# A change to a kernel

A Trainium2 kernel in raw Bass. Each change is traced through the code before it is run; then its result is given, and at the end why.

## The inputs

From the reference program:

~~~python
D_MODEL = 1024
BATCH = 1
SEQ = 2048
DEPTH = 1
DEC_BATCH = 8
DEC_SEQ = 8
PAST_LEN = 16384
PAGE_SIZE = 128
N_MIXERS = 2
SSM_WIDTH = D_MODEL // 2
SSM_GROUP = 16
SSM_GROUPS = SSM_WIDTH // SSM_GROUP
SSM_STATE = 64
SGU_WIDTH = D_MODEL
SGU_HEADS = 8
SGU_HEAD_DIM = SGU_WIDTH // SGU_HEADS
CHUNK = 128
N_EXPERT_GROUPS = 4
EXPERTS_PER_GROUP = 4
N_EXPERTS = N_EXPERT_GROUPS * EXPERTS_PER_GROUP
TOP_K = 2
D_EXPERT = D_MODEL // 4
EPS = 1e-6
kernel_name = "hybrid_s5_sgu_hmoe_step"
_drawn_inputs = setup_inputs
def setup_inputs(seed: int = 0) -> dict:
    key = jax.random.key(seed)
    ks = jax.random.split(key, 32)
    f32 = jnp.float32
    n = jnp.arange(SSM_STATE, dtype=f32)
    return {
        "x_prompt": _normal(ks[0], (BATCH, SEQ, D_MODEL), 1.0),
        "x_sample": _normal(ks[1], (DEC_BATCH, DEC_SEQ, D_MODEL), 1.0),
        "state_ssm_re": _normal(ks[2], (DEC_BATCH, SSM_GROUPS, SSM_STATE), 0.1),
        "state_ssm_im": _normal(ks[3], (DEC_BATCH, SSM_GROUPS, SSM_STATE), 0.1),
        "norm_mix": 1.0 + _normal(ks[4], (DEPTH, D_MODEL), 0.05),
        "norm_ffn": 1.0 + _normal(ks[5], (DEPTH, D_MODEL), 0.05),
        "norm_final": 1.0 + _normal(ks[6], (D_MODEL,), 0.05),
        "ssm_w_in": _normal(ks[7], (D_MODEL, SSM_WIDTH), D_MODEL ** -0.5),
        "ssm_lambda_re": -0.5 + _normal(ks[8], (SSM_GROUPS, SSM_STATE), 0.01),
        "ssm_lambda_im": math.pi * n[None, :] + _normal(ks[9], (SSM_GROUPS, SSM_STATE), 0.01),
        "ssm_log_step": jax.random.uniform(ks[10], (SSM_GROUPS,), f32, math.log(1e-3), math.log(1e-1)),
        "ssm_b_re": _normal(ks[11], (SSM_GROUPS, SSM_STATE, SSM_GROUP), (2 * SSM_GROUP) ** -0.5),
        "ssm_b_im": _normal(ks[12], (SSM_GROUPS, SSM_STATE, SSM_GROUP), (2 * SSM_GROUP) ** -0.5),
        "ssm_c_re": _normal(ks[13], (SSM_GROUPS, SSM_GROUP, SSM_STATE), (2 * SSM_STATE) ** -0.5),
        "ssm_c_im": _normal(ks[14], (SSM_GROUPS, SSM_GROUP, SSM_STATE), (2 * SSM_STATE) ** -0.5),
        "ssm_d": 1.0 + _normal(ks[15], (SSM_GROUPS, SSM_GROUP), 0.1),
        "ssm_w_out": _normal(ks[16], (SSM_WIDTH, 2 * D_MODEL), SSM_WIDTH ** -0.5),
        "sgu_w_in": _normal(ks[17], (D_MODEL, 2 * SGU_WIDTH), D_MODEL ** -0.5),
        "sgu_norm_g": 1.0 + _normal(ks[18], (SGU_WIDTH,), 0.05),
        "sgu_norm_b": _normal(ks[19], (SGU_WIDTH,), 0.02),
        "sgu_w_s": _normal(ks[20], (SGU_HEADS, CHUNK, CHUNK), CHUNK ** -0.5),
        "sgu_b_s": 1.0 + _normal(ks[21], (SGU_HEADS, CHUNK), 0.1),
        "sgu_w_out": _normal(ks[22], (SGU_WIDTH, D_MODEL), SGU_WIDTH ** -0.5),
        "moe_router_group": _normal(ks[23], (DEPTH, D_MODEL, N_EXPERT_GROUPS), D_MODEL ** -0.5),
        "moe_router_expert": _normal(ks[24], (DEPTH, D_MODEL, N_EXPERTS), D_MODEL ** -0.5),
        "moe_w_gate": _normal(ks[25], (DEPTH, N_EXPERTS, D_MODEL, D_EXPERT), D_MODEL ** -0.5),
        "moe_w_up": _normal(ks[26], (DEPTH, N_EXPERTS, D_MODEL, D_EXPERT), D_MODEL ** -0.5),
        "moe_w_down": _normal(ks[27], (DEPTH, N_EXPERTS, D_EXPERT, D_MODEL), D_EXPERT ** -0.5),
    }
def setup_inputs(seed=0):
    import zlib
    import numpy as np
    out = dict(_drawn_inputs(seed))
    spreads = {}
    factors = {}
    for name, (base, spread) in spreads.items():
        noise = np.random.default_rng([zlib.crc32(name.encode()), seed]).standard_normal(out[name].shape)
        drawn = base * np.exp(spread * noise) if base else spread * noise
        out[name] = jnp.asarray(drawn.astype(out[name].dtype))
    for name, factor in factors.items():
        out[name] = (out[name] * factor).astype(out[name].dtype)
    return out
~~~

## The kernel

This version passes the check below. Parts that the changes do not touch are left out, as marked.

~~~python
from contextlib import ExitStack
import concourse.bass as bass
from concourse import mybir
F32 = mybir.dt.float32
I32 = mybir.dt.int32
U32 = mybir.dt.uint32
F32R = mybir.dt.float32r
ALU = mybir.AluOpType
ACT = mybir.ActivationFunctionType
AX = mybir.AxisListType.X
ds = bass.ds
P = 128
D = 1024
SEQ, DECB, DECS = 2048, 8, 8
L = 8
NCH = DECB + SEQ // L
NP_CH = SEQ // L
NT = NCH * L
KD = D // P
W = 512
G, GC, ST = 32, 16, 64
PR = G // 2
CB = W // P
# ... lines 24 to 27 left out
DE = 256
SLOTS = (2 * NT + NE * (P - 1)) // P
EPS = 1e-6
INV_2PI = 0.15915494309189535
ROUND = 12582912.0
PI_HI, PI_MID, PI_LO = 6.28125, 0.0019350051879882812, 3.0199159819e-07
PI_IN = 3.1415925
RSQRT_SEED = 1597463007.0
EW = KD * 2 * DE + (DE // P) * D
CUTS, UP_CUTS = 3, 2
CW = EW // CUTS
PIECES = KD + 1
END = (4, 8, 9)
FULL = 2 * NT // P
GAP = 1024
C_EXP, C_AT, C_NEXT, C_COL = (i * SLOTS for i in range(4))
COLS, REC = NE * TT, 5
TOKEN, SUM_AT, OUT_AT, CW_, ROOT = range(REC)
BATCHES = ((0, 7), (7, 12), (12, 15), (15, TT))
ROUTE_A, POS_AT, ROUTE_B = (8, 13, 15), (10, 15), (10, 15)
# ... lines 48 to 53 stand in the diff
FILLS = 1 + 2 * (G // 4)
K_AT, TURN_AT, E_DVE = 11, 13, 5
RING = 8
AHEAD = 4
BIG = 65536.0
def hybrid_kernel(nc, x_rows, x_first, x_cols, s0, par, bc_in, d_in, gmix, gffn, gfin, w_in, w_out, w_route,
                  w_gu, w_dn, y_out, st_out):
    yD = nc.dram_tensor("y_by_block", (CB, P, 8, NCH), F32, kind="Internal").ap()
    x2D = nc.dram_tensor("x_mid", (NT, D), F32, kind="Internal").ap()
    sumD = nc.dram_tensor("x_sums", (NT, D), F32, kind="Internal").ap()
    tabD = nc.dram_tensor("records", (P * COLS, REC), F32, kind="Internal").ap()
    outer = ExitStack()
    with outer:
        scope = [outer]
        def sb(name, shape, dt=F32):
            return scope[0].enter_context(nc.sbuf_tensor(name, shape, dt))
        def sem(name):
            return outer.enter_context(nc.semaphore(name))
        def cut(ap, n):
            return ap[0:n]
        pbig = outer.enter_context(nc.psum_tensor("pbig", [P, 8, 512], F32))
# ... lines 75 to 91 left out
        U = sb("U", [P, G, NCH])
        FO = sb("FO", [P, 2, PR, DECB + 1])
        mix = ExitStack()
        scope[0] = mix
        E = sb("E", [P, 2, PR, L * GC])
        tabs = sb("tabs", [P, 2224])
        BC = tabs[:, 0:1024].rearrange("p (a r c) -> p a r c", a=4, c=GC)
        BB = tabs[:, 1024:1536].rearrange("p (a r c) -> p a r c", a=2, c=GC)
        PW = tabs[:, 1536:1968].rearrange("p (a l r) -> p a l r", a=3, r=PR)
        PH = tabs[:, 1968:2224].rearrange("p (a l r) -> p a l r", a=2, r=PR)
        WT = sb("WT", [P, 2, PR, NP_CH])
        CL = sb("CL", [P, 2, PR, (L + 1) * GC])
        PAR = sb("PAR", [P, 3, PR])
        s0_sb = sb("s0_sb", [P, 2, PR, DECB])
        d_sb = sb("d_sb", [P, G])
# ... lines 107 to 109 left out
        F0 = sb("F0", [P, 2, PR, DECB])
        asq = sb("asq", [P, TA])
        rin = sb("rin", [P, TA])
        epsc = sb("epsc", [P, 1])
        aonly = ExitStack()
        scope[0] = aonly
        w1L = sb("w1L", [P, KD, W], F32R)
        w1H = sb("w1H", [P, KD, W], F32R)
        xT = [sb(f"xT{b}", [P, KD, P]) for b in range(2)]
        xH = [sb(f"xH{b}", [P, KD, P], F32R) for b in range(2)]
        xL = [sb(f"xL{b}", [P, KD, P], F32R) for b in range(2)]
        us = sb("us", [P, G, L, GC])
        p1 = sb("p1", [P, (L + 1) * PR * GC // 2])
        Kp = sb("Kp", [P, 8, L * GC])
        kd = sb("kd", [P, 8, GC])
        w1 = U[:, :, :].rearrange("p g k -> p (g k)")[:, 0:KD * W].rearrange("p (k c) -> p k c", c=W)
        us8 = WT[0:DECB, :, :, :].rearrange("p a r k -> p (a r k)")[:, 0:L * W].rearrange("p (g j c) -> p g j c", j=L, c=GC)
        AN = Kp[:, :, :].rearrange("p g k -> p (g k)")[:, 0:5 * 9 * PR].rearrange("p (f l r) -> p f l r", f=5, l=9)
        wt_tmp = U[:, 24:G, DECB + HALF:NCH]
        bt8 = low[:, 2 * D:2 * D + 8 * GC].rearrange("p (r c) -> p r c", c=GC)
        bt = [p1[:, k * 8 * GC:(k + 1) * 8 * GC].rearrange("p (r c) -> p r c", c=GC) for k in range(4)]
        aonly.close()
        bonly = ExitStack()
# ... lines 133 to 141 stand in the diff
        cst = ExitStack()
        scope[0] = cst
        w2H, w2L = [None] * 4, [None] * 4
        w2H[2] = sb("w2H2", [P, CB, 512], F32R)
        ysH = [sb("ysH0", [P, CB, P], F32R)]
        ysL = [sb("ysL0", [P, CB, P], F32R)]
        ys = [sb("ys0", [P, CB, P])]
        logit = sb("logit", [P, TT, 20])
        late = sb("late", [P, 2, TT])
        eid = sb("eid", [P, 2, TT])
        place = sb("place", [P, 2, TT])
        high = sb("high", [P, 2, TT])
        tokf = sb("tokf", [P, TT])
        tokB = sb("tokB", [P, TT])
        desc = sb("desc", [P, 4])
        R1 = [sb(f"R1{i}", [P, TT]) for i in range(2)]
        ytail = sb("ytail", [P, 8, NCH])
        w2L[2] = sb("w2L2", [P, CB, 512], F32R)
        w2H[3] = sb("w2H3", [P, CB, 512], F32R)
        w2L[3] = sb("w2L3", [P, CB, 512], F32R)
# ... lines 162 to 168 left out
        xr = [U[:, 24:G, :].rearrange("p g k -> p (g k)")[:, b * D:(b + 1) * D] for b in range(2)]
# ... lines 170 to 198 left out
        WL = sb("WL", [P, 2 * EW], F32R)
        est = ExitStack()
        scope[0] = est
        xg = [sb(f"xg{r}", [P, D]) for r in range(RING)]
        xgH = [sb(f"xgH{b}", [P, KD, P], F32R) for b in range(2)]
        xgL = [sb(f"xgL{b}", [P, KD, P], F32R) for b in range(2)]
        sl = sb("sl", [P, DE])
        hh = [sb(f"hh{b}", [P, DE]) for b in range(2)]
        hTH = [sb(f"hTH{b}", [P, 2, P], F32R) for b in range(2)]
        hTL = [sb(f"hTL{b}", [P, 2, P], F32R) for b in range(2)]
        fo = [sb(f"fo{r}", [P, D]) for r in range(4)]
        ess = sb("ess", [P, 2])
        emean = sb("emean", [P, 2])
        eroot = sb("eroot", [P, 2])
        gap = sb("gap", [P, GAP])
        WH = sb("WH", [P, 2 * EW], F32R)
        WR = sb("WR", [P, EW])
        est.close()
        wst.close()
# ... lines 218 to 224 stand in the diff
            gat0 gat1 gat2 gat3 xgt_done xgt_evac xgt_lo gu_done h_done sl_done ht_done ht_evac hi_split lo_split dn_done dn_evac wts0 wts1 wts2
ag0 ag1 ag2 ag3 as0 as1 as2 as3 os0 os1 os2 os3 acc_sq mean_set root_set fo_done_e ht_hi""".split()
        S = {n: sem(n) for n in names}
        block = outer.enter_context(nc.Block())
        NC = 12
        def early(t, n=2):
            return isinstance(t, int) and t < n
        def used(eng, t):
            return eng.value_load(ctrl[0:1, ds(C_AT + t, 1)], min_val=0, max_val=EW) != SKIP
        def unused(eng, t):
            return eng.value_load(ctrl[0:1, ds(C_AT + t, 1)], min_val=0, max_val=EW) == SKIP
        class Chain:
            def __init__(self, eng, s):
                self.eng, self.s, self.n = eng, s, 0
            def go(self, ins):
                self.n += 1
                ins.then_inc(self.s, 1)
            def __call__(self, ins):
                self.go(ins)
                self.eng.wait_ge(self.s, self.n)
        def a_rows(t):
            return P if t else DECB * L
        @block.sync
        def _(sp):
            def x_load(t):
                b, rows = t % 2, a_rows(t)
                if t >= 2:
                    sp.wait_ge(S["xl_done"], t - 1)
                sp.dma_start(xT[b][:, :, 0:rows], x_cols[t][:, :, 0:rows]).then_inc(S[f"x_in{b}"], 16)
            def row_load(t):
# ... lines 255 to 259 left out
                else:
                    h, j = divmod(t - 1, L)
                    k = j * NCH + DECB + h * HALF
# ... lines 263 to 269 left out
            for dst_, src in ((BC[:, :, :, :], bc_in), (s0_sb[:, :, :, :], s0), (d_sb[:, :], d_in)):
# ... lines 271 to 276 left out
            for t in range(2, TA):
                x_load(t)
                row_load(t)
                if t == 2:
                    sp.wait_ge(S["us_done"], 1)
                    for j in range(L):
                        sp.dma_start(us8[:, :, j, :], us[j * DECB:(j + 1) * DECB, :, L - 1, :]).then_inc(S["us8_in"], 16)
            sp.wait_ge(S["um_done"], TA)
            sp.wait_ge(S["k_full"], G // 8)
            for n in range(G // 8):
                sp.wait_ge(S["t_zero"], n + 1)
# ... lines 288 to 290 left out
            sp.wait_ge(S["tr_done"], FILLS)
            sp.dma_start(w2[:, :, :], w_out).then_inc(S["wout_in"], 16)
            sp.wait_ge(S["sq_done"], TA)
            sp.dma_start(gl_b, gfin.partition_broadcast(P)).then_inc(S["gl_in"], 16)
            for cb in range(CB - 1):
                sp.wait_ge(S["gelu_done"], 8 * (cb + 1))
# ... lines 297 to 302 left out
            for q in range(4):
                sp.wait_ge(S["gelu_done"], 8 * cb + 2 * q + 2)
# ... lines 305 to 313 left out
            sp.wait_ge(S["fo_done"], 2 * PR)
            sp.dma_start(st_out, FO[:, :, :, :]).then_inc(S["st_stored"], 16)
# ... lines 316 to 341 left out
            table = tabD.rearrange("(p c) w -> p c w", p=P)
            sp.dma_start(tab[:, 0:1, :], table[:, 0:1, :]).then_inc(S["tab_first"], 16)
            sp.dma_start(tab[:, 1:COLS, :], table[:, 1:COLS, :]).then_inc(S["tab_ready"], 16)
# ... lines 345 to 352 left out
        def _(pool):
# ... lines 354 to 365 left out
            def cmul(ore, oim, are, aim, bre, bim, ta, tb):
                ch(pool.tensor_tensor(ta, are, bre, ALU.mult))
                ch(pool.tensor_tensor(ore, aim, bim, ALU.mult))
                ch(pool.tensor_tensor(ore, ta, ore, ALU.subtract))
# ... lines 370 to 379 left out
            for h in (slice(0, hp), slice(hp, PR)):
                cre, cim = over_d(BC[:, 2, :, :], h), over_d(BC[:, 3, :, :], h)
                wre, wimn = over_c(PW[:, 0, :, :], h), over_c(PW[:, 2, :, :], h)
                lre, lim = v4(CL[:, 0, h, :]), v4(CL[:, 1, h, :])
# ... lines 384 to 389 left out
                ch(pool.tensor_tensor(lim, ta, lim, ALU.subtract))
# ... lines 391 to 400 left out
            pool.wait_ge(S["tr_done"], 1)
            ch(pool.memset(WT[:, 0, :, 0:1], 1.0))
            ch(pool.memset(WT[:, 1, :, 0:1], 0.0))
            for l in range(8):
                n = 1 << l
                if n == NP_CH // 2:
                    pool.memset(p1[:, 0:1], 0.0).then_inc(S["wt_half"], 1)
                    pool.wait_ge(S["wt_half"], 1)
                h = slice(0, PR if n < NP_CH // 2 else hp)
                m = h.stop
                pre = PH[:, 0, l, h].unsqueeze(2).to_broadcast([P, m, n])
                pim = PH[:, 1, l, h].unsqueeze(2).to_broadcast([P, m, n])
                tl = p1[:, 0:m * n].rearrange("p (r k) -> p r k", k=n)
                cmul(WT[:, 0, h, n:2 * n], WT[:, 1, h, n:2 * n], WT[:, 0, h, 0:n], WT[:, 1, h, 0:n], pre, pim, tl, None)
            pre = PW[:, 0, L, :].unsqueeze(2).to_broadcast([P, PR, DECB])
            pim = PW[:, 1, L, :].unsqueeze(2).to_broadcast([P, PR, DECB])
            cmul(F0[:, 0, :, :], F0[:, 1, :, :], s0_sb[:, 0, :, :], s0_sb[:, 1, :, :], pre, pim,
                 p1[:, 0:PR * DECB].rearrange("p (r k) -> p r k", k=DECB), None)
            pool.memset(p1[:, 0:1], 0.0).then_inc(S["tabs_ready"], 1)
# ... lines 420 to 449 stand in the diff
                b, rows = t % 2, P if t < TF else LAST
                if part == 0:
                    if t == 0:
                        pool.wait_ge(S["y_in"], 16 * (CB - 1) * 8)
                        pool.wait_ge(S["v_done"], PR)
                    if t >= 2:
                        pool.wait_ge(S["ys_lo"], 2 * t - 2)
                    pool.tensor_copy(ys[b][:, 0:CB - 1, 0:rows], yflat[:, 0:CB - 1, t * P:t * P + rows]).then_inc(S["ys_done"], 1)
                else:
                    if t == 0:
                        pool.wait_ge(S["y_tail"], 16 * 8)
                    pool.tensor_copy(ys[b][:, CB - 1, 0:rows], ylast[:, t * P:t * P + rows]).then_inc(S["ys_done"], 1)
            c_copy(0, 0)
            pool.wait_ge(S["y_done"], G)
            pool.iota(desc[:, :], [[-1, 4]], base=4, channel_multiplier=0, allow_small_or_imprecise_dtypes=True).then_inc(S["consts"], 1)
            pool.iota(tokf[:, :], [[P, TT]], base=0, channel_multiplier=1, allow_small_or_imprecise_dtypes=True).then_inc(S["consts"], 1)
            pool.iota(tokB[:, :], [[P, TT]], base=int(BIG), channel_multiplier=1, allow_small_or_imprecise_dtypes=True).then_inc(S["consts"], 1)
            pool.iota(slotc[:, :], [[0, 1]], base=0, channel_multiplier=1, allow_small_or_imprecise_dtypes=True).then_inc(S["consts"], 1)
            def file_rows(t, batch):
# ... lines 469 to 474 left out
            for part in range(2):
                c_copy(1, part)
            ch(pool.memset(tab[:, :, :], 0.0))
            pool.iota(tab[:, :, SUM_AT:OUT_AT + 1].bitcast(U32), [[0, COLS], [0, 2]], base=int(BIG), channel_multiplier=0).then_inc(S["tab_set"], 1)
            for t in range(2, 15):
                for part in range(2):
                    c_copy(t, part)
# ... lines 482 to 484 left out
            for part in range(2):
                c_copy(15, part)
            for t in range(4, 7):
                file_rows(t, 0)
            for part in range(2):
                c_copy(16, part)
# ... lines 491 to 578 left out
        def _(act):
# ... lines 580 to 583 left out
            act.activation(sm[:, 4, :], sm[:, 1, :], ACT.Exp, scale=float(L)).then_inc(S["act_small"], 1)
            def x_hi(t):
                b, rows = t % 2, a_rows(t)
                act.wait_ge(S[f"x_in{b}"], 16 * (t // 2) + 16)
                if t >= 2:
                    act.wait_ge(S["um_done"], t - 1)
                act.activation(xH[b][:, :, 0:rows], xT[b][:, :, 0:rows], ACT.Copy).then_inc(S["xh_done"], 1)
            def x_root(t):
# ... lines 592 to 597 left out
                act.activation(rin[0:rows, t:t + 1], asq[0:rows, t:t + 1], ACT.Sqrt, scale=1.0 / D, bias=epsc[0:rows, :]).then_inc(S["std_done"], 1)
            def w1_hi(k):
                act.wait_ge(S[f"win{k}"], 16)
                act.activation(w1H[:, k, :], w1[:, k, :], ACT.Copy, scale=gm_sb[:, k:k + 1]).then_inc(S["w1_hi"], 1)
            def spread(q):
                act.wait_ge(S["tr_done"], q + 1)
                bank = pbig[:, 4 + q % 4, :]
                if q == 0:
                    act.wait_ge(S["w1_lo"], KD)
                    act.activation(U[:, :, 0:DECB], bank[:, 0:G * DECB].rearrange("p (g k) -> p g k", g=G), ACT.Copy).then_inc(S["ue_act"], 1)
                else:
                    h, f = divmod(q - 1, 8)
                    k = DECB + h * HALF
                    act.activation(U[:, 4 * f:4 * f + 4, k:k + HALF], bank.rearrange("p (g k) -> p g k", g=4), ACT.Copy).then_inc(S["ue_act"], 1)
            def k_out():
                act.wait_ge(S["k_done"], 1)
                for n in range(G // 8):
                    rows = slice(2 * n * GC, (2 * n + 1) * GC)
                    for h in range(2):
                        act.activation(Kp[rows, :, :].rearrange("c (r h) k -> c r h k", h=2)[:, :, h, :],
                                       pbig[rows, 6 + h, :].rearrange("p (g k) -> p g k", g=4), ACT.Copy).then_inc(S["k_evac"], 1)
            def turned(f):
                act.wait_ge(S["et_done"], f + 1)
                act.activation(E[:, :, 2 * f:2 * f + 2, :], pbig[:, 6 + f % 2, :].rearrange("p (a r m) -> p a r m", a=2, r=2), ACT.Copy).then_inc(S["et_evac"], 1)
# ... lines 622 to 634 left out
            for t in range(TA):
                if 1 <= t < TA - 1:
# ... lines 637 to 641 left out
                    for q in range(2, 9, 2):
                        spread(q)
                if t == K_AT:
                    k_out()
                if t >= TURN_AT:
                    turned(2 * (t - TURN_AT))
                    turned(2 * (t - TURN_AT) + 1)
            for q in range(10, FILLS, 2):
                spread(q)
            def b_gelu(r):
                for g in range(2):
                    act.wait_ge(S["y_done"], 2 * r + g + 1)
                    act.activation(U[:, 2 * r + g, :], pbig[:, 4 + 2 * (r % 2) + g, 0:NCH], ACT.Gelu_apprx_tanh).then_inc(S["gelu_done"], 1)
            def w2_hi(n):
                act.activation(w2H[n][:, :, :], w2[:, :, n * 512:(n + 1) * 512], ACT.Copy).then_inc(S["w2_hi"], 1)
            def c_y_hi(t, part):
                b, rows = t % 2, P if t < TF else LAST
                act.wait_ge(S["ys_done"], 2 * t + part + 1)
                if t >= 2 and part == 0:
# ... lines 661 to 668 stand in the diff
            b_gelu(PR - 2)
            act.wait_ge(S["turned_on"], 2 * PR)
            w2_hi(3)
            c_y_hi(0, 0)
            b_gelu(PR - 1)
            act.wait_ge(S["y_done"], G)
            w2_hi(0)
            w2_hi(1)
            def c_gate(t):
                rows = P if t < TF else LAST
                if t >= 1:
                    act.wait_ge(S["x2_done"], t)
                    act.wait_ge(S["ssq_done"], t)
                for n in range(2):
                    act.wait_ge(S["a_done"], 4 * t + 1 + n)
                    act.activation(sg[0:rows, n * 512:(n + 1) * 512], pbig[0:rows, 2 + n, :], ACT.Sigmoid).then_inc(S["sig_done"], 1)
            def c_square(t):
                b, rows = t % 2, P if t < TF else LAST
                act.wait_ge(S["x2_done"], t + 1)
                act.activation(sg[0:rows, :], x2[b][0:rows, :], ACT.Square, accum_out=ssq[0:rows, t:t + 1]).then_inc(S["ssq_done"], 1)
            def c_turned(t):
                rows = P if t < TF else LAST
                for n in range(2):
# ... lines 692 to 694 left out
                    act.activation(xnT[:, 4 * n:4 * n + 4, 0:rows],
                                   pbig[:, 4 + n, :].rearrange("p (a m) -> p a m", a=4)[:, :, 0:rows], ACT.Copy).then_inc(S["xt_evac"], 1)
            def c_routed(t):
# ... lines 698 to 700 left out
                act.activation(logit[0:rows, t, :], pbig[0:rows, 6, 0:20], ACT.Copy,
                               scale=rr[0:rows, t:t + 1]).then_inc(S["rl_evac"], 1)
# ... lines 703 to 708 left out
            def cut_hi(to, c):
                if c < UP_CUTS:
                    for k in range(4 * c, 4 * c + 4):
                        act.activation(WH[:, ds(to + k * 2 * DE, 2 * DE)], WR[:, k * 2 * DE:(k + 1) * 2 * DE], ACT.Copy,
                                       scale=gf_p[:, k:k + 1]).then_inc(S["hi_split"], 1)
                else:
                    act.activation(WH[:, ds(to + c * CW, CW)], WR[:, c * CW:(c + 1) * CW], ACT.Copy).then_inc(S["hi_split"], 1)
            c_y_hi(0, 1)
            for part in range(2):
                c_y_hi(1, part)
            for t in range(TT):
# ... lines 720 to 727 left out
                if t + 2 < TT:
                    for part in range(2):
                        c_y_hi(t + 2, part)
# ... lines 731 to 737 left out
            def e_x(s, b):
                if not early(s):
                    act.wait_ge(S["gu_done"], s - 1)
                for n in range(2):
                    act.wait_ge(S["xgt_done"], 2 * s + n + 1)
                    act.activation(xgH[b][:, 4 * n:4 * n + 4, :], pbig[:, 4 + n, :].rearrange("p (a m) -> p a m", a=4), ACT.Copy).then_inc(S["xgt_evac"], 1)
            def e_silu(s, b):
# ... lines 745 to 747 left out
                act.activation(sl[:, :], pbig[:, 6, 0:DE], ACT.Silu, scale=recs[:, s, ROOT:ROOT + 1]).then_inc(S["sl_done"], 1)
            def e_ht_hi(s, b):
# ... lines 750 to 752 left out
                act.activation(hTH[b][:, :, :], pbig[:, 7, 0:2 * P].rearrange("p (a m) -> p a m", a=2), ACT.Copy).then_inc(S["ht_hi"], 1)
# ... lines 754 to 813 left out
        def _(pe):
            def a_tile(t):
                b, rows = t % 2, a_rows(t)
                pe.wait_ge(S["xh_done"], t + 1)
                pe.wait_ge(S["xl_done"], t + 1)
                if t >= 3:
                    pe.wait_ge(S["us_done"], t - 2)
                for k in range(KD):
# ... lines 822 to 826 left out
                    mm = pe.matmul(out, xL[b][:, k, 0:rows], w1H[:, k, :], start=False, stop=(k == KD - 1))
                mm.then_inc(S["um_done"], 1)
            def a_spread(q):
# ... lines 830 to 834 left out
                if q == 0:
                    pe.wait_ge(S["us8_in"], 16 * L)
                    for g in range(G):
                        mm = pe.transpose(bank[:, g * DECB:(g + 1) * DECB], us8[:, g, :, :].rearrange("p j c -> p (j c)"), ident[0:DECB, 0:DECB])
                else:
# ... lines 840 to 842 left out
                    for n in range(4):
                        g = 4 * f + n
                        mm = pe.transpose(bank[:, n * P:(n + 1) * P], us[:, g, :, :].rearrange("p j c -> p (j c)"), ident[:, :])
                mm.then_inc(S["tr_done"], 1)
            def k_groups():
                pe.wait_ge(S["cl_ready"], 1)
                for q in range(4):
                    for a in range(2):
                        for n in range(G // 8):
                            for h in range(2):
                                r = 4 * n + q
                                mm = pe.matmul(pbig[2 * n * GC:(2 * n + 1) * GC, 6 + h, q * P:(q + 1) * P], BB[h * ST:(h + 1) * ST, a, r, :],
                                               CL[h * ST:(h + 1) * ST, a, r, 0:L * GC], start=(a == 0), stop=(a == 1))
                mm.then_inc(S["k_done"], 1)
            def e_spread(f):
                if f == 0:
                    pe.wait_ge(S["e_pool"], 1)
                    pe.wait_ge(S["e_dve"], 1)
                    pe.wait_ge(S["k_evac"], G // 4)
# ... lines 862 to 864 left out
                for a in range(2):
                    for r in range(2):
                        mm = pe.transpose(bank[:, (2 * a + r) * P:(2 * a + r + 1) * P], E[:, a, 2 * f + r, :], ident[:, :])
                mm.then_inc(S["et_done"], 1)
            pe.wait_ge(S["c_pool"], 1)
            for t in range(TA):
# ... lines 871 to 881 left out
            for q in range(9, FILLS):
                a_spread(q)
            def b_state(r):
                b = r % 2
                if r == 0:
                    pe.wait_ge(S["ue_act"], 5)
                    pe.wait_ge(S["et_evac"], PR // 2)
                if r % 2 == 0:
                    q = 9 + r // 2
                    pe.wait_ge(S["ue_dve" if q % 2 else "ue_act"], q // 2 + 1)
                if r >= 2:
                    pe.wait_ge(S["v_used"], r - 1)
                for a in range(2):
                    for g in range(2):
                        h = g * ST
                        mm = pe.matmul(pbig[h:h + ST, 2 * b + a, 0:NCH], E[:, a, r, h:h + ST], U[:, 2 * r + g, :], start=True, stop=True)
                mm.then_inc(S["v_done"], 1)
            def b_out(r):
                b = r % 2
                if r == 0:
                    pe.wait_ge(S["ue_act"], 9)
# ... lines 903 to 921 stand in the diff
                if r + 2 < PR:
                    b_state(r + 2)
                b_out(r)
            pe.wait_ge(S["v_used"], PR)
            def c_proj(t, ns, ks=range(CB)):
                b, rows = t % 2, P if t < TF else LAST
                for n in ns:
                    if n == 2 or t == 0:
                        pe.wait_ge(S["ys_lo"], 2 * t + 1)
                    if t == 0:
                        pe.wait_ge(S["w2_lo"], (2, 3, 0, 1).index(n) + 1)
                    else:
                        pe.wait_ge(S["sig_done" if n >= 2 else "x2_done"], 2 * t - 3 + n if n >= 2 else t)
                    for k in ks:
                        if k == CB - 1:
                            pe.wait_ge(S["ys_lo"], 2 * t + 2)
                        pe.matmul(pbig[0:rows, n, :], ysH[b][:, k, 0:rows], w2H[n][:, k, :], start=(k == 0), stop=False)
                        pe.matmul(pbig[0:rows, n, :], ysH[b][:, k, 0:rows], w2L[n][:, k, :], start=False, stop=False)
                        mm = pe.matmul(pbig[0:rows, n, :], ysL[b][:, k, 0:rows], w2H[n][:, k, :], start=False, stop=(k == CB - 1))
                    if k == CB - 1:
                        mm.then_inc(S["a_done"], 1)
            def c_turn(t):
                b, rows = t % 2, P if t < TF else LAST
                pe.wait_ge(S["x2_done"], t + 1)
                for n in range(2):
                    if t >= 1:
                        pe.wait_ge(S["xt_evac"], 2 * t - 1 + n)
                    for k in range(4):
                        mm = pe.transpose(pbig[:, 4 + n, k * P:k * P + rows], x2[b][0:rows, (4 * n + k) * P:(4 * n + k + 1) * P],
                                          ident[0:rows, 0:rows])
                    mm.then_inc(S["xt_done"], 1)
            def c_logit(t):
# ... lines 954 to 957 left out
                for k in range(KD):
                    mm = pe.matmul(pbig[0:rows, 6, 0:20], xnT[:, k, 0:rows], wr_sb[:, k, :], start=(k == 0), stop=(k == KD - 1))
                mm.then_inc(S["rl_done"], 1)
# ... lines 961 to 968 left out
            for t in range(TT):
                if t == 0:
                    c_proj(0, (2, 3, 0, 1), range(CB - 1))
                    c_proj(0, (2, 3, 0, 1), (CB - 1,))
                    pe.wait_ge(S["gelu_done"], G)
# ... lines 974 to 995 left out
            for c in range(4):
                mm = pe.matmul(pbig[0:1, 1, c * SLOTS:(c + 1) * SLOTS], words_f[:, c:c + 1], ident[:, 0:SLOTS], start=True, stop=True)
            mm.then_inc(S["words_done"], 1)
            pe.wait_ge(S["ctl_done"], 1)
            pe.nop().then_inc(S["dn_done"], 1)
            def e_turn(s, r):
                pe.wait_ge(S[f"gat{r % 4}"], 4 * (s - r % 4) + 16)
                for n in range(2):
# ... lines 1004 to 1006 left out
                    for k in range(4):
                        mm = pe.transpose(pbig[:, 4 + n, k * P:(k + 1) * P], xg[r][:, (4 * n + k) * P:(4 * n + k + 1) * P], ident[:, :])
                    mm.then_inc(S["xgt_done"], 1)
            def e_up(s, b, off, e):
# ... lines 1011 to 1020 left out
                for k in range(KD):
                    mm = pe.matmul(pbig[:, 6, :], xgL[b][:, k, :], WH[:, ds(off + k * 2 * DE, 2 * DE)], start=False, stop=(k == KD - 1))
                mm.then_inc(S["gu_done"], 1)
            def e_hturn(s, b):
# ... lines 1025 to 1027 left out
                for k in range(2):
                    mm = pe.transpose(pbig[:, 7, k * P:(k + 1) * P], hh[b][:, k * P:(k + 1) * P], ident[:, :])
                mm.then_inc(S["ht_done"], 1)
            def e_down(s, b, off, e):
# ... lines 1032 to 1036 left out
                for n in range(2):
                    for k in range(2):
# ... lines 1039 to 1041 left out
                        mm = pe.matmul(pbig[:, n, :], hTL[b][:, k, :], WH[:, w], start=False, stop=(k == 1))
                mm.then_inc(S["dn_done"], 1)
# ... lines 1044 to 1080 left out
        def _(dve):
# ... lines 1082 to 1095 left out
            ch(ts(n_, n_, ROUND, None, ALU.subtract))
# ... lines 1097 to 1101 left out
            def w1_lo(k):
                dve.wait_ge(S["w1_hi"], k + 1)
                stt(w1L[:, k, :], w1[:, k, :], gm_sb[:, k:k + 1], w1H[:, k, :].bitcast(F32), ALU.mult, ALU.subtract).then_inc(S["w1_lo"], 1)
            def x_lo(t):
                b, rows = t % 2, a_rows(t)
                dve.wait_ge(S["xh_done"], t + 1)
                tt(xL[b][:, :, 0:rows], xT[b][:, :, 0:rows], xH[b][:, :, 0:rows].bitcast(F32), ALU.subtract).then_inc(S["xl_done"], 1)
            def x_scale(t):
# ... lines 1110 to 1115 left out
                if t == L + 1:
                    for q in range(1, 9, 2):
                        spread(q)
                    dve.wait_ge(S["tr_done"], 9)
                dve.wait_ge(S["um_done"], t + 1)
                ts(us[0:rows, :, j, :], pbig[0:rows, t % 3, :].rearrange("p (g c) -> p g c", c=GC), rin[0:rows, t:t + 1], None, ALU.mult).then_inc(S["us_done"], 1)
            def spread(q):
                dve.wait_ge(S["tr_done"], q + 1)
                h, f = divmod(q - 1, 8)
                k = DECB + h * HALF
                dve.tensor_copy(U[:, 4 * f:4 * f + 4, k:k + HALF], pbig[:, 4 + q % 4, :].rearrange("p (g k) -> p g k", g=4)).then_inc(S["ue_dve"], 1)
            def cmul(ore, oim, are, aim, bre, bim, tmp):
# ... lines 1128 to 1132 left out
                ch.go(tt(ore, ta, tb, ALU.subtract))
# ... lines 1134 to 1158 left out
            def inputs_turned():
# ... lines 1160 to 1172 left out
                ch(tt(ci, q[0], q[1], ALU.subtract))
                ch(tt(ci, ci, den, ALU.mult))
                dve.wait_ge(S["bc_in"], 48)
                for h in range(2):
                    r = slice(8 * h, 8 * h + 8)
# ... lines 1178 to 1180 left out
            def e_table(j):
                bre, bim = BB[:, 0, :, :], BB[:, 1, :, :]
                for h in range(2):
                    r = slice(8 * h, 8 * h + 8)
# ... lines 1185 to 1189 left out
            def k_diagonal():
                for n in range(G // 8):
                    p = slice(2 * n * GC, (2 * n + 1) * GC)
# ... lines 1193 to 1195 left out
                    tt(Kp[p, :, 0:GC], Kp[p, :, 0:GC], kd[p, :, :], ALU.add).then_inc(S["k_full"], 1)
            def turn_table(part):
                n, h = NP_CH // 2, slice(8, PR)
# ... lines 1199 to 1202 left out
                if part == 0:
# ... lines 1204 to 1206 left out
                    ch(tt(ore, wt_tmp, ore, ALU.subtract))
# ... lines 1208 to 1211 left out
                    dve.memset(sm[:, 9, :], 0.0).then_inc(S["wt_rest"], 1)
            for t in range(TA):
                if 1 <= t < TA - 1:
                    x_lo(t + 1)
                if t == 0:
                    powers()
                if t == 1:
                    inputs_turned()
                if 3 <= t < 3 + E_DVE:
                    e_table(t - 3)
                if t == 2 + E_DVE:
                    dve.memset(sm[:, 9, :], 0.0).then_inc(S["e_dve"], 1)
                if t == K_AT + 1:
                    k_diagonal()
                if t in (TA - 2, TA - 1):
                    turn_table(t - TA + 2)
                x_scale(t)
            for q in range(9, FILLS, 2):
                spread(q)
# ... lines 1231 to 1264 stand in the diff
                k = slice(0, CB - 1) if part == 0 else slice(CB - 1, CB)
                tt(ysL[b][:, k, 0:rows], ys[b][:, k, 0:rows], ysH[b][:, k, 0:rows].bitcast(F32), ALU.subtract).then_inc(S["ys_lo"], 1)
            def w2_lo(n):
# ... lines 1268 to 1274 stand in the diff
            w2_lo(0)
            w2_lo(1)
            dve.wait_ge(S["rt_in"], 32)
            dve.wait_ge(S["y_done"], G)
            for k in range(KD):
                ts(wr_sb[:, k, :], wr_sb[:, k, :], gf_p[:, k:k + 1], None, ALU.mult).then_inc(S["wr_scaled"], 1)
            dve.memset(rr[:, :], 0.0).then_inc(S["rr_zero"], 1)
            dve.wait_ge(S["rr_zero"], 1)
            def c_mix(t):
                b, rows = t % 2, P if t < TF else LAST
                at = [0]
                def lk(ins):
                    at[0] += 1
                    ins.then_inc(S["dchc"], 1)
                    dve.wait_ge(S["dchc"], NC * t + at[0])
                dve.wait_ge(S[f"xr_in{b}"], 8 * (t - b) + 16)
                if t >= 2:
                    dve.wait_ge(S[f"x2_st{b}"], 16 * (t - b))
                    dve.wait_ge(S["xt_done"], 2 * t - 2)
# ... lines 1294 to 1316 left out
            def route_a(n):
                lo, hi = BATCHES[n]
                T_, B_, m = slice(lo, hi), slice(0, hi - lo), hi - lo
# ... lines 1320 to 1334 left out
                tt(R3[0][:, T_, :], logit[:, T_, 0:NG], peak[0][:, B_, 0:1].to_broadcast([P, m, 4]), ALU.subtract).then_inc(S["exp_in"], 1)
# ... lines 1336 to 1338 left out
                dch.go(tt(gap5[:, B_, :], mx2, mx1, ALU.subtract))
# ... lines 1340 to 1355 left out
            def route_b(n):
                lo, hi = BATCHES[n]
                T_, m = slice(lo, hi), hi - lo
# ... lines 1359 to 1388 left out
            def cut_piece(to, e, k):
                if k < KD:
                    w = ds(to + k * 2 * DE, 2 * DE)
                    dve.wait_ge(S["hi_split"], e * PIECES + (k + 1))
                    stt(WL[:, w], WR[:, k * 2 * DE:(k + 1) * 2 * DE], gf_p[:, k:k + 1], WH[:, w].bitcast(F32),
                        ALU.mult, ALU.subtract).then_inc(S["lo_split"], 1)
                else:
                    w = ds(to + UP_CUTS * CW, CW)
                    dve.wait_ge(S["hi_split"], e * PIECES + PIECES)
                    tt(WL[:, w], WR[:, UP_CUTS * CW:], WH[:, w].bitcast(F32), ALU.subtract).then_inc(S["lo_split"], 1)
# ... lines 1399 to 1402 left out
            for part in range(2):
                c_y_lo(1, part)
            for t in range(TT):
                c_mix(t)
                if t + 2 < TT:
                    for part in range(2):
                        c_y_lo(t + 2, part)
# ... lines 1410 to 1435 left out
            dch.go(tt(h_, slotc[:, :], beg, ALU.subtract))
# ... lines 1437 to 1458 left out
            def e_x_lo(s, b):
                for n in range(2):
# ... lines 1461 to 1463 left out
                    tt(xgL[b][:, 4 * n:4 * n + 4, :], pbig[:, 4 + n, :].rearrange("p (a m) -> p a m", a=4),
                       xgH[b][:, 4 * n:4 * n + 4, :].bitcast(F32), ALU.subtract).then_inc(S["xgt_lo"], 1)
# ... lines 1466 to 1470 left out
            def e_ht(s, b):
# ... lines 1472 to 1475 left out
                tt(hTL[b][:, :, :], ht, hTH[b][:, :, :].bitcast(F32), ALU.subtract).then_inc(S["ht_evac"], 1)
# ... lines 1477 to 1546 left out
def kernel(**inputs):
# ... lines 1548 to 1551 left out
    def order(p, s):
        rows = np.concatenate([s.reshape(NCH - NP_CH, L, -1), p.reshape(NP_CH, L, -1)], 0)
        return np.ascontiguousarray(rows.transpose(1, 0, 2))
    def states(x):
        x = x.reshape(x.shape[:-2] + (PR, 2, ST))
# ... lines 1557 to 1561 left out
    sample = x[:, :DECB].reshape(L * DECB, D)
    tiles = [np.concatenate([sample, np.zeros((P - L * DECB, D), x.dtype)], 0)]
    for h in range(2):
        tiles += [x[j, DECB + h * HALF:DECB + (h + 1) * HALF] for j in range(L)]
    x_cols = np.stack(tiles, 0).reshape(TA, P, KD, P).transpose(0, 3, 2, 1)
    s0 = np.stack([states(a["state_ssm_re"]), states(a["state_ssm_im"])], 1)
    step = np.broadcast_to(a["ssm_log_step"][:, None], (G, ST))
    par = np.stack([states(v) for v in (a["ssm_lambda_re"], a["ssm_lambda_im"], step)], 1)
    def chans(v):
        return v.reshape(PR, 2, ST, GC).transpose(1, 2, 0, 3).reshape(P, PR, GC)
    bc = np.stack([chans(a["ssm_b_re"]), chans(a["ssm_b_im"]),
                   chans(a["ssm_c_re"].transpose(0, 2, 1)), chans(a["ssm_c_im"].transpose(0, 2, 1))], 1)
    dd = np.broadcast_to(a["ssm_d"].T[None], (L, GC, G)).reshape(P, G)
# ... lines 1575 to 1592 left out
    st_out = nc.dram_tensor("out_st", (P, 2, PR, DECB + 1), F32, kind="ExternalOutput").ap()
# ... lines 1594 to 1596 left out
    y = np.asarray(r.results[0]["out_y"]).reshape(L, NCH, D).transpose(1, 0, 2)
    st = np.asarray(r.results[0]["out_st"]).reshape(2, ST, 2, PR, DECB + 1)
    st = st.transpose(2, 4, 3, 0, 1).reshape(2, DECB + 1, G, ST)
    c = np.ascontiguousarray
    return (c(y[DECB:].reshape(1, SEQ, D)), c(y[:DECB].reshape(DECB, DECS, D)),
            c(st[0, DECB:]), c(st[1, DECB:]), c(st[0, :DECB]), c(st[1, :DECB]), None)
~~~

## The check

Each version is built for the chip and then run in the instruction-level simulator with its race detector on. The run must end, and the outputs must be finite and agree with the reference within bounds. A version can fail by a data race, a semaphore race, a deadlock, NaN or inf, wrong values, a read of memory that it has not written, or a refusal by the build. The simulator fills memory that was never written with NaN and refuses most reads of bytes that still belong to an earlier tile.

## Change 1, to the kernel above

~~~diff
--- before.py
+++ after.py
@@ -48,6 +48,7 @@
 SKIP = 1
 MOST = max(hi - lo for lo, hi in BATCHES)
 FIRST = 4
+SB = 3
 NQ = 1 + NG
 TA = 1 + 2 * L
 HALF = NP_CH // 2
@@ -133,9 +134,12 @@
         scope[0] = bonly
         T = sb("T", [P, G, L * GC])
         r1 = [sb(f"r1{b}", [P, 2, NP_CH]) for b in range(2)]
-        r2 = [sb(f"r2{b}", [P, 2, NP_CH]) for b in range(3)]
-        z = [sb(f"z{b}", [P, 2, NP_CH]) for b in range(2)]
-        Sp = [sb(f"Sp{b}", [P, 2, NCH + 1]) for b in range(2)]
+        r2 = sb("r2", [P, 2, NP_CH])
+        z = sb("z", [P, 2, NP_CH])
+        turned_c = sb("turned_c", [P, SB, 2, NCH + 1])
+        turned_s = sb("turned_s", [P, SB, 2, NCH + 1])
+        Sc, Ss = ([v[:, b, :, :] for b in range(SB)] for v in (turned_c, turned_s))
+        CLn = sb("CLn", [P, PR, L * GC])
         w2 = sb("w2", [P, CB, 2 * D])
         bonly.close()
         mix.close()
@@ -218,7 +222,7 @@
         names = """par_in gm_in bc_in win0 win1 win2 win3 win4 win5 win6 win7 rt_in gl_in dch act_small c_g1 c_pool eps_set ld_done
             x_in0 x_in1 xrow_in0 xrow_in1 w1_hi w1_lo xh_done xl_done sq_done std_done rin_done um_done us_done us8_in tr_done ue_act ue_dve
             pws_ready pool_chain cl_ready e_pool e_dve wt_half tabs_ready wt_rest k_done k_evac k_full et_done et_evac
-            t_zero t_in0 t_in1 t_in2 t_in3 v_done v_used rot_done z_done scan_done turned_on sp_zero sp_done fo_done y_done gelu_done
+            t_zero t_in0 t_in1 t_in2 t_in3 v_done v_used rot_done z_done scan_done turned_on sp_zero sp_head cl_neg fo_done y_done gelu_done
             y_stored y_in y_tail st_stored
             wout_in w2_hi w2_lo ys_done ys_hi ys_lo a_done sig_done x2_done xr_in0 xr_in1 x2_st0 x2_st1 wr_scaled rr_zero xt_done xt_evac rl_done rl_evac ssq_done dchc
             dchd exp_d consts tab_set tab_clear d_ready pos_done pos_read idx_done tab_in tab_first tab_ready tot_done words_set words_done ctl_done exp_in rec_set
@@ -420,30 +424,18 @@
             pool.wait_ge(S["um_done"], TA)
             pool.wait_ge(S["xl_done"], TA)
             pool.memset(T[:, 0:8, :], 0.0).then_inc(S["t_zero"], 1)
-            for b in range(2):
-                pool.memset(Sp[b][:, :, DECB:DECB + 1], 0.0).then_inc(S["sp_zero"], 1)
-            def b_mix(r):
-                b, q = r % 2, r % 3
-                pool.wait_ge(S["rot_done"], 2 * r + 2)
-                pool.tensor_tensor(z[b][:, 0, :], r1[b][:, 0, :], r2[q][:, 1, :], ALU.add).then_inc(S["z_done"], 1)
-                pool.tensor_tensor(z[b][:, 1, :], r1[b][:, 1, :], r2[q][:, 0, :], ALU.subtract).then_inc(S["z_done"], 1)
-            def b_states(r):
-                b, q = r % 2, r % 3
-                if r >= 2:
-                    pool.wait_ge(S["y_done"], 2 * r - 2)
-                pool.tensor_copy(Sp[b][:, :, 0:DECB], s0_sb[:, :, r, :]).then_inc(S["sp_done"], 1)
+            for b in range(SB):
+                pool.memset(Sc[b][:, :, DECB:DECB + 1], 0.0).then_inc(S["sp_zero"], 1)
+                pool.memset(Ss[b][:, :, 0:DECB + 1], 0.0).then_inc(S["sp_zero"], 1)
+            def b_final(r):
+                b = r % SB
                 pool.wait_ge(S["turned_on"], 2 * r + 2)
-                pool.tensor_tensor(Sp[b][:, 0, DECB + 1:NCH + 1], z[b][:, 0, :], r2[q][:, 1, :], ALU.subtract).then_inc(S["sp_done"], 1)
-                pool.tensor_tensor(Sp[b][:, 1, DECB + 1:NCH + 1], z[b][:, 1, :], r2[q][:, 0, :], ALU.add).then_inc(S["sp_done"], 1)
-                pool.wait_ge(S["sp_done"], 3 * r + 3)
-                pool.tensor_copy(FO[:, :, r, DECB:DECB + 1], Sp[b][:, :, NCH:NCH + 1]).then_inc(S["fo_done"], 2)
-            b_mix(0)
+                pool.tensor_tensor(FO[:, 0, r, DECB:DECB + 1], Sc[b][:, 0, NCH:NCH + 1], Ss[b][:, 1, NCH:NCH + 1], ALU.subtract).then_inc(S["fo_done"], 1)
+                pool.tensor_tensor(FO[:, 1, r, DECB:DECB + 1], Sc[b][:, 1, NCH:NCH + 1], Ss[b][:, 0, NCH:NCH + 1], ALU.add).then_inc(S["fo_done"], 1)
             for r in range(PR):
-                if r + 1 < PR:
-                    b_mix(r + 1)
                 if r < 3:
                     pool.memset(T[:, 8 * r + 8:8 * r + 16, :], 0.0).then_inc(S["t_zero"], 1)
-                b_states(r)
+                b_final(r)
             yflat = U[:, :, :].rearrange("p (b i) k -> p b (i k)", b=CB)
             ylast = ytail[:, :, :].rearrange("p i k -> p (i k)")
             def c_copy(t, part):
@@ -661,8 +653,24 @@
                     act.wait_ge(S["a_done"], 4 * t - 4)
                 k = slice(0, CB - 1) if part == 0 else slice(CB - 1, CB)
                 act.activation(ysH[b][:, k, 0:rows], ys[b][:, k, 0:rows], ACT.Copy).then_inc(S["ys_hi"], 1)
+            def b_head(r):
+                act.activation(Sc[r % SB][:, :, 0:DECB], s0_sb[:, :, r, :], ACT.Copy).then_inc(S["sp_head"], 1)
+            def cl_turned(h):
+                r = slice(8 * h, 8 * h + 8)
+                act.activation(CLn[:, r, :], CL[:, 0, r, GC:(L + 1) * GC], ACT.Copy, scale=-1.0).then_inc(S["cl_neg"], 1)
+            act.wait_ge(S["um_done"], TA)
+            act.wait_ge(S["xl_done"], TA)
+            act.wait_ge(S["tr_done"], FILLS)
+            act.wait_ge(S["k_full"], G // 8)
+            for r in range(SB):
+                b_head(r)
+            for h in range(2):
+                cl_turned(h)
             for r in range(PR - 2):
                 b_gelu(r)
+                if r + SB < PR:
+                    act.wait_ge(S["y_done"], 2 * r + 2)
+                    b_head(r + SB)
             act.wait_ge(S["wout_in"], 16)
             act.wait_ge(S["v_done"], PR)
             w2_hi(2)
@@ -903,19 +911,28 @@
                     pe.wait_ge(S["ue_dve"], 8)
                 if r % 4 == 0:
                     pe.wait_ge(S[f"t_in{r // 4}"], 16 * L)
-                pe.wait_ge(S["sp_done"], 3 * r + 3)
-                pe.wait_ge(S["sp_zero"], 2)
+                if r % 8 == 0:
+                    pe.wait_ge(S["cl_neg"], r // 8 + 1)
+                pe.wait_ge(S["sp_zero"], 2 * SB)
+                pe.wait_ge(S["sp_head"], r + 1)
                 if r >= 2:
                     pe.wait_ge(S["gelu_done"], 2 * r - 2)
+                q = r % SB
                 outs = [pbig[:, 4 + 2 * b + g, 0:NCH] for g in range(2)]
                 for g in range(2):
                     pe.matmul(outs[g], T[:, 2 * r + g, :], U[:, 2 * r + g, :], start=True, stop=False)
+                def part(table, states, last):
+                    for g in range(2):
+                        h = slice(g * ST, (g + 1) * ST)
+                        mm = pe.matmul(outs[g], table[h, :], states[h, 0:NCH], start=False, stop=last)
+                        if last:
+                            mm.then_inc(S["y_done"], 1)
+                pe.wait_ge(S["turned_on"], 2 * r + 1)
                 for a in range(2):
-                    for g in range(2):
-                        h = g * ST
-                        mm = pe.matmul(outs[g], CL[h:h + ST, a, r, GC:(L + 1) * GC], Sp[b][h:h + ST, a, 0:NCH], start=False, stop=(a == 1))
-                        if a == 1:
-                            mm.then_inc(S["y_done"], 1)
+                    part(CL[:, a, r, GC:(L + 1) * GC], Sc[q][:, a, :], False)
+                pe.wait_ge(S["turned_on"], 2 * r + 2)
+                part(CL[:, 1, r, GC:(L + 1) * GC], Ss[q][:, 0, :], False)
+                part(CLn[:, r, :], Ss[q][:, 1, :], True)
             b_state(0)
             b_state(1)
             for r in range(PR):
@@ -1231,34 +1248,53 @@
             dve.wait_ge(S["tabs_ready"], 1)
             dve.wait_ge(S["um_done"], TA)
             dve.wait_ge(S["xh_done"], TA)
+            dve.wait_ge(S["k_full"], G // 8)
             dve.wait_ge(S["tr_done"], FILLS)
             def turns(r):
                 return [WT[:, a:a + 1, r, :].to_broadcast([P, 2, NP_CH]) for a in range(2)]
             def b_rot(r):
-                b, q = r % 2, r % 3
+                b = r % 2
                 v = pbig[:, 2 * b:2 * b + 2, DECB:NCH]
                 dve.wait_ge(S["v_done"], r + 1)
-                if r >= 2:
-                    dve.wait_ge(S["turned_on"], 2 * r - 2)
+                if r >= 1:
+                    dve.wait_ge(S["z_done"], 2 * r)
                 tt(r1[b][:, :, :], v, turns(r)[0], ALU.mult).then_inc(S["rot_done"], 1)
-                if r >= 3:
-                    dve.wait_ge(S["sp_done"], 3 * r - 6)
-                tt(r2[q][:, :, :], v, turns(r)[1], ALU.mult).then_inc(S["rot_done"], 1)
+                tt(r2[:, :, :], v, turns(r)[1], ALU.mult).then_inc(S["rot_done"], 1)
                 tt(FO[:, :, r, 0:DECB], pbig[:, 2 * b:2 * b + 2, 0:DECB], F0[:, :, r, :], ALU.add).then_inc(S["v_used"], 1)
             def b_scan(r):
-                b, q = r % 2, r % 3
+                b = r % 2
                 dve.wait_ge(S["z_done"], 2 * r + 2)
                 mg = mag8[:, r:r + 1].to_broadcast([P, NP_CH])
                 for a in range(2):
-                    dve.tensor_tensor_scan(r1[b][:, a, :], mg, z[b][:, a, :], 0.0, ALU.mult, ALU.add).then_inc(S["scan_done"], 1)
+                    dve.tensor_tensor_scan(r1[b][:, a, :], mg, z[:, a, :], 0.0, ALU.mult, ALU.add).then_inc(S["scan_done"], 1)
+            def b_mix(r):
+                b = r % 2
+                dve.wait_ge(S["rot_done"], 2 * r + 2)
+                if r >= 1:
+                    dve.wait_ge(S["scan_done"], 2 * r - 1)
+                tt(z[:, 0, :], r1[b][:, 0, :], r2[:, 1, :], ALU.add).then_inc(S["z_done"], 1)
+                if r >= 1:
+                    dve.wait_ge(S["scan_done"], 2 * r)
+                tt(z[:, 1, :], r1[b][:, 1, :], r2[:, 0, :], ALU.subtract).then_inc(S["z_done"], 1)
+            def b_turn(r):
+                b, q = r % 2, r % SB
+                if r >= SB:
+                    dve.wait_ge(S["y_done"], 2 * (r - SB) + 2)
+                    dve.wait_ge(S["fo_done"], 2 * (r - SB) + 2)
                 dve.wait_ge(S["scan_done"], 2 * r + 2)
-                tt(z[b][:, :, :], r1[b][:, :, :], turns(r)[0], ALU.mult).then_inc(S["turned_on"], 1)
-                tt(r2[q][:, :, :], r1[b][:, :, :], turns(r)[1], ALU.mult).then_inc(S["turned_on"], 1)
+                tt(Sc[q][:, :, DECB + 1:NCH + 1], r1[b][:, :, :], turns(r)[0], ALU.mult).then_inc(S["turned_on"], 1)
+                tt(Ss[q][:, :, DECB + 1:NCH + 1], r1[b][:, :, :], turns(r)[1], ALU.mult).then_inc(S["turned_on"], 1)
             b_rot(0)
+            b_mix(0)
             for r in range(PR):
                 if r + 1 < PR:
+                    if r >= 1:
+                        dve.wait_ge(S["turned_on"], 2 * r)
                     b_rot(r + 1)
                 b_scan(r)
+                if r + 1 < PR:
+                    b_mix(r + 1)
+                b_turn(r)
             def c_y_lo(t, part):
                 b, rows = t % 2, P if t < TF else LAST
                 dve.wait_ge(S["ys_hi"], 2 * t + part + 1)
@@ -1268,7 +1304,8 @@
                 m = (2, 3, 0, 1).index(n)
                 dve.wait_ge(S["w2_hi"], m + 1)
                 tt(w2L[n][:, :, :], w2[:, :, n * 512:(n + 1) * 512], w2H[n][:, :, :].bitcast(F32), ALU.subtract).then_inc(S["w2_lo"], 1)
-            dve.wait_ge(S["sp_done"], 3 * PR)
+            dve.wait_ge(S["turned_on"], 2 * PR)
+            dve.wait_ge(S["fo_done"], 2 * PR)
             w2_lo(2)
             c_y_lo(0, 0)
             w2_lo(3)
~~~

### Trace

**Step 1. The hunks in order.**
- Constant: `SB = 3` is added.
- Buffers: `r2` and `z` become single. `Sp` becomes `turned_c` and `turned_s` with three slots each. `CLn` is new. `w2` follows them.
- Semaphores: `sp_done` leaves; `sp_head` and `cl_neg` arrive.
- Pool: zeroes for three slots, `b_final` replaces `b_states`, and `b_mix` leaves.
- ACT: `b_head` and `cl_turned`, with four waits before them.
- PE `b_out`: new waits, and eight state matmuls instead of four, on banks 4 to 7.
- DVE: `b_rot`, `b_scan`, `b_mix`, `b_turn` and a new loop order; `w2_lo(2)` gets other waits.

**Step 2. Does the space hold, and what lies under the new buffers?**
The aonly bytes per partition, by offset:
- w1L at 0, w1H at 16384, xT at 32768, xH at 40960, xL at 49152.
- us at 57344, p1 at 73728, Kp at 78336, kd at 82432, end 82944.

The new bonly:
- T at 0, r1 at 16384, r2 at 20480, z at 22528.
- turned_c at 24576 (6360 bytes), turned_s at 30936, CLn at 37296 (8192 bytes), w2 at 45488, end 78256.

The end is below aonly's, even with some padding, so the peak does not rise here. `w2` formerly ended at 67728. It now covers all of `us` and most of `p1`, and stops before `Kp`.

**Step 3. Can the `w2` load overwrite live `us` or `p1`?**
SP waits for `um_done` TA, `k_full`, `t_zero` 1 to 4 and `tr_done` FILLS before `dma_start(w2...)`. The last `us` readers are the transposes that raise `tr_done` to 17. The us8 DMAs were awaited by PE through `us8_in`. Pool's last use of `p1` is the memset with `tabs_ready`, which precedes the T memsets on Pool. Each Q7 core takes its share in order, and an instruction completes when all eight are done, as the Trainium skill's GPSIMD page says. A full `t_zero` therefore comes after `p1`. DVE's printed table work uses `wt_tmp` in U; its left-out lines precede the `us_done` increments that the transposes need. No overlap in time is found.

**Step 4. The other reused bytes.**
turned_c lies on w1H, turned_s on w1H and xT, and CLn on xT1, xH0 and part of xH1. Pool waits for `um_done` TA and `xl_done` TA. The last `um_done` follows PE's wait for `xh_done`, so ACT's xT reads are over too. ACT repeats both waits. DVE waits for `um_done` and `xh_done` and owns the xL work. r1, r2 and z lie on w1H, whose readers are done by `um_done` TA.

The later cst buffers start at mix's base. Those printed lie on E, tabs and WT. `w2_hi(2)` and `ys[0]` touch E after `v_done` PR. `w2L[2]` and `w2L[3]` touch WT, and `w2_lo(2)` follows `turned_on` 32. The cst lines after `w2L3` and the expert weight loads are left out, so the moved `w2` against those cannot be checked.

**Step 5. ACT's sources.**
`b_head` reads `s0_sb`. ACT waits for `k_full` 4, which DVE raises after its `bc_in` 48, so the load is ordered. `cl_turned` reads CL: `k_done`, awaited in `k_out`, follows PE's `cl_ready`. The operands are SBUF fp32 with an immediate scale of -1.0, which is legal. For r=0..2 the heads use slots 0, 1, 2. After `b_gelu(0)`, `y_done` 2 permits `b_head(3)` in slot 0. After r=12, `y_done` 26 permits head 15. This gives 16 heads, and PE waits for `r + 1`.

**Step 6. DVE by hand.**
- Before the loop: rot(0) writes r1[0] and r2. mix(0) waits for `rot_done` 2, writes z, and `z_done` becomes 2.
- r=0: rot(1) waits for `z_done` 2, so r2 is free. scan(0) writes r1[0], which mix(0) has finished reading. mix(1) waits for `rot_done` 4, then `scan_done` 1 for z[0] and 2 for z[1]. turn(0) waits for `scan_done` 2 and writes slot 0.
- r=1: `turned_on` 2 frees r1[0] for rot(2), and `z_done` 4 frees r2. scan(1) finds `z_done` 4.
- r=7: `turned_on` 14 covers turn(6), whose r1[0] rot(8) overwrites. mix(8) waits for `scan_done` 15 and 16. turn(7) waits for `y_done` 10 and `fo_done` 10, the ends of r=4 in slot 1.
- r=15: no rot or mix follows. turn(15) waits for `y_done` 26 and `fo_done` 26, and `turned_on` ends at 32.

The missing `turned_on` wait at r=0 needs a look: rot(1) writes r1[1], unused until then. Every read after write on this queue has a semaphore; the Trainium skill's VectorE page says that the DRAIN after each op does not make such a read safe.

**Step 7. Pool and FO.**
`b_final(r)` waits for `turned_on` 2r+2, reads column NCH and raises `fo_done` by 1 twice, so 32 is reached for `2 * PR`. The memsets give `sp_zero` 6, which PE waits for. Column 8 of Sc and columns 0 to 8 of Ss are never written by a turn, which starts at 9, so the zeroes last through slot reuse. ACT writes only 0 to 7 of Sc. FO columns 0 to 7 come from DVE before `turned_on`, so the store after `fo_done` is ordered on them.

**Step 8. Is the algebra the same?**
The old states were S0 = c0 - s1 and S1 = c1 + s0. The output CL0·S0 + CL1·S1 becomes CL0·c0 + CL1·c1 + CL1·s0 - CL0·s1. The code uses `CL[:, 0]` and `CL[:, 1]` with Sc, `CL[:, 1]` with Ss[0], and CLn with Ss[1]. The signs and slice GC:144 agree. The heads enter once, because the Ss heads are zero. `b_final` repeats c0 - s1 and c1 + s0.

**Step 9. PE groups and banks.**
The T matmul has `start=True`, only the CLn part has `stop=True`, and `y_done` rises once per g. The two g outputs are separate banks, so one group's flag clears nothing of another. For r=2 the banks 4 and 5 wait for `gelu_done` 2. b_state writes banks 0 to 3 only. `cl_neg` 1 at r=0 and 2 at r=8 match the two halves. The Sc part waits for 2r+1 and the Ss part for 2r+2, in DVE's order.

**Step 10. Can it lock?**
turn(3) needs b_out(0), which needs `t_in0`, `sp_head` 1, `cl_neg` 1 and `turned_on` 2; none needs turn(3). T memset 4 follows final(1), which needs `turned_on` 4, reached without any `y_done`. b_state(r+2) needs `v_used` r+1 from rot(r), which lies in DVE trip r-1. At r=3 that is trip 2, whose turn has no `y_done` wait. ACT's `tr_done` 17 comes after its own spreads have drained the banks. No cycle appears.

**Step 11. Names and semaphores.**
All printed uses of `sp_done` are gone. Whether a left-out line still names it or `Sp` is not visible. The total grows by one. Each semaphore touched has a single incrementing engine; `z_done` moved whole to DVE.

**Step 12. Weighing.**
No fault was found. The riskiest new access is the `w2` load over `p1` and all of `us`; `sp.wait_ge(S["tr_done"], FILLS)` together with the `t_zero` waits closes it. The slot reuse is closed by `y_done` and `fo_done` in `b_turn`. What remains is the left-out overlays against the moved `w2`. The forecast is a pass.

Verdict before the run: it passes the check (chance of passing: 83 in 100).

### Result

The version passed the check. It also gave the right result on a Trainium2 chip.

## Why change 1 passed

A near version failed with a data race:

~~~text
RaceCondition: Single-core race (core 0)
WRITE(w2) without proper synchronization with prior op READ(Kp) that updates t_in0 to 128, but this WRITE only waited on t_in0 >= 0. Both are SDMA packets (numbered per (queue, engine) ring, over the whole run, in the order their producers registered them): prior is packets on HWDGE queue of SP (qSPDynamicHW) engines 0,1,2,3,4,5,6,7,8,9,10,11,12,13,14,15 (#64 on engine 0); current is packets on HWDGE queue of SP (qSPDynamicHW) engines 0,1,2,3,4,5,6,7,8,9,10,11,12,13,14,15 (#89 on engine 0): the two DMAs spray these bytes over their engines differently (or the simulator does not know which engi [cut]
[cut]
~~~

From that version to this one:

~~~diff
--- before.py
+++ after.py
@@ -137,6 +137,7 @@
         r2 = sb("r2", [P, 2, NP_CH])
         z = sb("z", [P, 2, NP_CH])
-        Sc = [sb(f"Sc{b}", [P, 2, NCH + 1]) for b in range(SB)]
-        Ss = [sb(f"Ss{b}", [P, 2, NCH + 1]) for b in range(SB)]
+        turned_c = sb("turned_c", [P, SB, 2, NCH + 1])
+        turned_s = sb("turned_s", [P, SB, 2, NCH + 1])
+        Sc, Ss = ([v[:, b, :, :] for b in range(SB)] for v in (turned_c, turned_s))
         CLn = sb("CLn", [P, PR, L * GC])
         w2 = sb("w2", [P, CB, 2 * D])
~~~

The weakest place is the end of `w2`. In the `aonly` layout `us` starts at 57344, `p1` at 73728 and `Kp` at 78336. The SP queue loads `w2` after `um_done`, `k_full`, `t_zero` and `tr_done`. These waits cover `us` and `p1`, but no printed wait on `t_in0` precedes the load, and the message confirms that the write waited only on `t_in0 >= 0`. DMAs that read `Kp` may therefore still be in flight. Within one ring, a later packet's write comes after an earlier packet's read, but the DMA page says that nothing orders DMAs across the 16 engines. The message reports that the two DMAs spray these bytes over their engines differently, or that the simulator cannot tell, so without a wait only disjoint bytes keep this right.

One slot of `[P, 2, NCH + 1]` is 2120 bytes. The near version allocates six such tensors. If each allocation is rounded up to 32 bytes (inferred; the printed code does not state it), they take 6 × 2144 = 12864 bytes. Then `CLn` starts at 37440, `w2` at 45632, and `w2` ends at 78400, 64 bytes inside `Kp`. That fits the reported WRITE(w2) against READ(Kp).

`turned_c = sb("turned_c", [P, SB, 2, NCH + 1])` and its twin take 2 × 6368 = 12736 bytes. `w2` then ends at 78272, 64 bytes below `Kp`. Without rounding both versions would end at 78256, so the message supports rounding. The deciding rule comes from the message and the DMA page.

The trace in hindsight. The forecast was right. Step 2 decided it with "stops before `Kp`", which is true, but its unrounded sum left 80 bytes; with the rounding inferred from the near run it is 64. "with some padding" was tied only to the peak, never to this edge. Step 12 is false in ranking: it says `tr_done` "together with the `t_zero` waits closes it". Those waits close `us` and `p1`, but nothing printed orders the load after the reads of `Kp`; the address gap does. Step 3 never asks about those DMAs, whose lines are left out. The pass settles, for the simulator, step 4's doubt about left-out overlays and step 11's about leftover names. The recounts in steps 6, 7, 9 and 10 hold.

To carry over. When a change moves a DMA destination over reused SBUF, add up the layout with each allocation's rounding and compare its end with the next old buffer. Where they meet, look for a wait on the completion semaphore of the DMAs that read that buffer, since one queue orders a later write after an earlier read only within one engine's ring, and nothing across engines.
